# A change to a kernel

A Trainium2 kernel in raw Bass. Each change is traced through the code before it is run; then its result is given, and at the end why.

## The inputs

From the reference program:

~~~python
D_MODEL = 2048
BATCH = 1
SEQ = 256
DEPTH = 1
CHUNK = 64
Q_BLOCK = 128
N_MIXERS = 3
RMS_EPS = 1e-6
SB_HEADS = 16
SB_HEAD_DIM = D_MODEL // SB_HEADS
HG_HEADS = 16
HG_KEY_DIM = D_MODEL // HG_HEADS
HG_VAL_DIM = D_MODEL // HG_HEADS
HG_WIDTH = HG_HEADS * HG_KEY_DIM
MLA_HEADS = 16
MLA_NOPE = 128
MLA_ROPE = 64
MLA_V = 128
MLA_Q_RANK = 768
MLA_KV_RANK = 512
ROPE_THETA = 10000.0
D_FF = 4 * D_MODEL
LEFT_CHUNKS = 8
BAND = LEFT_CHUNKS + 1
MIX_WIDTH = D_MODEL
ATTN_WIDTH = MIX_WIDTH // 2
POOL_WIDTH = MIX_WIDTH - ATTN_WIDTH
HEAD_DIM = 128
N_HEADS = ATTN_WIDTH // HEAD_DIM
REL_CLIP = 128
POOL_WINDOWS = (2, 4, 8, 16)
N_POOL_GROUPS = len(POOL_WINDOWS)
POOL_GROUP = POOL_WIDTH // N_POOL_GROUPS
IN_WIDTH = 3 * ATTN_WIDTH + POOL_WIDTH
D_FF_2 = 5632
CONV_WIDTH = 3
NORM_EPS = 1e-6
_drawn_inputs = setup_inputs
def setup_inputs(seed=0):
    out = dict(first_inputs(seed))
    for name, value in second_inputs(seed + 1).items():
        if name != "x":
            out[name + "_2"] = value
    return out
def setup_inputs(seed=0):
    import zlib
    import numpy as np
    out = dict(_drawn_inputs(seed))
    spreads = {}
    factors = {'norm_mix': 3.372,
     'norm_mlp': 2.848,
     'pre_mix_g_2': 3.315,
     'rel_bias_2': 4.647,
     'pool_scale_2': 3.78,
     'post_mix_g_2': 3.456,
     'pre_ffn_g_2': 3.311,
     'conv_b_2': 6.974,
     'post_ffn_g_2': 4.804}
    for name, (base, spread) in spreads.items():
        noise = np.random.default_rng([zlib.crc32(name.encode()), seed]).standard_normal(out[name].shape)
        drawn = base * np.exp(spread * noise) if base else spread * noise
        out[name] = __import__('jax').numpy.asarray(drawn.astype(out[name].dtype))
    for name, factor in factors.items():
        out[name] = (out[name] * factor).astype(out[name].dtype)
    return out
~~~

## The kernel

This version passes the check below. Parts that the changes do not touch are left out, as marked.

~~~python
import concourse.bass as bass
from concourse import mybir
from contextlib import ExitStack
F32 = mybir.dt.float32
F32R = mybir.dt.float32r
ALU = mybir.AluOpType
ACT = mybir.ActivationFunctionType
KT = 16
TOK = 256
STRIP = 512
NRAW = 6
NW = 5
# ... lines 13 to 15 left out
WINDOWS = (2, 4, 8, 16)
class Queue:
    def __init__(self, name, sem):
        self.name, self.sem, self.count, self.items, self.met = name, sem, 0, [], {}
    def waits(self, tokens):
        for sem, value in tokens:
            if self.met.get(sem.name, 0) < value:
                self.met[sem.name] = value
                self.items.append(lambda eng, s=sem, v=value: eng.wait_ge(s, v))
    def op(self, fn, *tokens):
        self.waits(tokens)
        self.count += 1
        self.items.append(lambda eng: fn(eng).then_inc(self.sem, 1))
        return (self.sem, self.count)
    def dma(self, out, in_, sem, total, *tokens):
        self.waits(tokens)
        self.items.append(lambda eng: eng.dma_start(out, in_).then_inc(sem, 16))
        return (sem, total)
# ... lines 34 to 36 left out
def build(nc, A, out):
    with ExitStack() as ctx:
        def sb(name, shape, dt=F32):
            return ctx.enter_context(nc.sbuf_tensor(name, shape, dt))
        def sem(name):
            return ctx.enter_context(nc.semaphore(name))
        xT = sb("xT", [128, KT, TOK])
        aHL = sb("aHL", [128, KT, 2 * TOK], F32R)
        QK = sb("QK", [128, 4096])
# ... lines 46 to 48 left out
        T0 = sb("T0", [128, 4, TOK])
        T1 = sb("T1", [128, 4, TOK])
        zs = sb("zs", [128, 1536])
        E = sb("E", [128, 1536])
# ... lines 53 to 55 left out
        gains = sb("gains", [128, 136])
        conv = sb("conv", [128, 4, 88])
        r_a = sb("r_a", [128, TOK])
        r_b = sb("r_b", [128, TOK])
        rcol = sb("rcol", [128, 2])
        small = sb("small", [128, 16])
        ic16 = sb("ic16", [128, 4, 16])
        ps = [ctx.enter_context(nc.psum_tensor(f"ps{i}", [128, 4, 512], F32)) for i in range(2)]
        def area(*specs):
            with ExitStack() as phase:
                return [phase.enter_context(nc.sbuf_tensor(n, sh, dt)) for n, sh, dt in specs]
# ... lines 67 to 71 left out
        A2, vb2, oHL2 = attention_area(2)
        hid2, = area(("hid2", [128, 24, 2 * TOK], F32R))
        xn = QK[:, :].rearrange("p (t n) -> p t n", t=2)
        qk = QK[:, :].rearrange("p (g w h q) -> p g w h q", g=2, w=2, h=4)
        mT = QK[:, :].rearrange("p (t q) -> p t q", t=KT)
        Bt = vb2[:, :].rearrange("p (h k) -> p h k", h=8)
        vbv = {n: v[:, :].rearrange("p (j t n) -> p j t n", j=2, t=2) for n, v in ((1, vb1), (2, vb2))}
        rawv = raw[:, :].rearrange("p (s n) -> p s n", s=NRAW)
        stage = raw[:, 0:4096].rearrange("p (t n) -> p t n", t=2)
        Z3 = zs[:, :].rearrange("p (h q) -> p h q", h=4)
        E3 = E[:, :].rearrange("p (h q) -> p h q", h=4)
        Z4 = zs[:, 0:1024].rearrange("p (t q) -> p t q", t=4)
        E4 = E[:, 0:1024].rearrange("p (t q) -> p t q", t=4)
        PE = Queue("pe", sem("s_pe"))
        AC = Queue("act", sem("s_act"))
        DV = Queue("dve", sem("s_dve"))
# ... lines 88 to 94 stand in the diff
        def tt(q, o, a, b, op, w=()):
            return q.op(lambda e: e.tensor_tensor(o, a, b, op), *w)
        def stt(o, a, s, b, op0, op1, w=()):
            return DV.op(lambda e: e.scalar_tensor_tensor(out=o, in0=a, scalar=s, in1=b, op0=op0, op1=op1), *w)
        def ts(o, a, s1, s2, op0, op1=None, w=()):
            if op1 is None:
                return DV.op(lambda e: e.tensor_scalar(o, a, s1, None, op0), *w)
            return DV.op(lambda e: e.tensor_scalar(o, a, s1, s2, op0, op1), *w)
        def mm(e, o, l, r, start, stop):
# ... lines 104 to 110 stand in the diff
            return now[0], free[f"set{now[0]}"]
        def side_set():
            return 1 - now[0], free[f"set{1 - now[0]}"]
        c_id0 = PO.op(lambda e: e.memset(ident[:, :], 0.0))
        c_tr0 = PO.op(lambda e: e.memset(tri[:, :], 1.0))
        c_one = PO.op(lambda e: e.memset(ones[:, :], 1.0))
        c_ident = PO.op(lambda e: e.affine_select(out=ident[:, :], in_=ident[:, :], compare_op=ALU.not_equal, fill=1.0,
                                                  base=0, pattern=[[-1, 128]], channel_multiplier=1), c_id0)
        c_tri = PO.op(lambda e: e.affine_select(out=tri[:, :], in_=tri[:, :], compare_op=ALU.is_ge, fill=0.0,
                                                base=0, pattern=[[-1, 128]], channel_multiplier=1), c_tr0)
# ... lines 121 to 127 stand in the diff
                     "post_ffn_g_2", "pool_scale_2"):
# ... lines 129 to 142 stand in the diff
            for j in range(4):
                r = tp(e, ps[s][:, 1, j * 88:(j + 1) * 88], vec[0:88, 1 + j, :], 88)
            return r
        k = PE.op(f, t_vec, c_ident)
        t_g = DV.op(lambda e, s=s: e.tensor_copy(gains[:, 0:120], ps[s][:, 0, 0:120]), k)
# ... lines 148 to 186 stand in the diff
            def f(e):
                for j in range(4):
                    r = mm(e, ps[s][:, 0, 0:TOK], ones[:, :], Z4[:, j, :], j == 0, j == 3)
                return r
            k = PE.op(f, *parts, *fr, c_one)
            mean, y, h = E4[:, 0, :], E4[:, 1, :], E4[:, 2, :]
            v = ts(mean, ps[s][:, 0, 0:TOK], 1.0 / 2048, EPS, ALU.mult, ALU.add, w=[k, *free["E"]])
            p = act(h, mean, ACT.Sqrt, w=[v, *free["E"]])
            p = DV.op(lambda e: e.reciprocal(y, h), p)
            a = tt(DV, h, y, y, ALU.mult, w=[p])
            a = tt(DV, h, h, mean, ALU.mult, w=[a])
            a = ts(h, h, -0.5, 1.5, ALU.mult, ALU.add, w=[a])
            a = tt(DV, dst[:, :], y, h, ALU.mult, w=[a, *w])
            free[f"set{s}"], free["E"], free["zs"] = [v], [a], [k]
            return a
        parts = [None] * 4
# ... lines 203 to 210 stand in the diff
                src = w[kp * 256:(kp + 1) * 256, col:col + STRIP].rearrange("(t p) n -> p t n", p=128)
                pieces.append(dict(src=src, shape=2, mov=mov, kt=2 * (kp - koff), tok=tok, kind=kind, first=n == 0,
# ... lines 213 to 220 stand in the diff
            a = act(T0[:, :, :], ps[s][:, :, TOK:2 * TOK], w=[k, *free["T0"]])
            b = tt(DV, dst, ps[s][:, :, 0:TOK], T0[:, :, :], ALU.add, w=[a, k, *w])
            free["T0"], free[f"set{s}"] = [b], [b]
            return b
        def add_to(dst, s, k, w=()):
            a = tt(DV, dst, dst, ps[s][:, :, TOK:2 * TOK], ALU.add, w=[k, *w])
            b = tt(DV, dst, dst, ps[s][:, :, 0:TOK], ALU.add, w=[a])
            free[f"set{s}"] = [b]
            return b
        def split_block(dst, src, w, wd=()):
            h = act(dst[:, :, 0:TOK], src, w=w)
            l = tt(DV, dst[:, :, TOK:2 * TOK], src, dst[:, :, 0:TOK].bitcast(F32), ALU.subtract, w=[h, *w, *wd])
            return [h, l]
        t_oHL = [None] * KT
        q_t, k_t, v_t, s_t, a_t = {}, {}, {}, {}, {}
        vfree, afree = {0: [], 1: []}, {0: [], 1: []}
        def evac_qk(which, g, scale, r, rtok):
            def f(s, k):
                b = common(s, k, w=free["T1"])
                c = stt(qk[:, g % 2, which, :, :], T1[:, :, :], scale, rows4(r), ALU.mult, ALU.mult,
                        w=[b, state[rtok], *free[f"qk{g % 2}"]])
                free["T1"] = [c]
                (k_t if which else q_t)[g] = c
            return f
        def evac_v(g, blk):
            def f(s, k):
                for t in range(2):
                    a = act(vbv[blk][:, g % 2, t, :], ps[s][:, t, :], w=[k, state["rcol"], *vfree[g % 2]],
                            scale=rcol[:, t:t + 1])
                free[f"set{s}"] = [a]
                v_t[g] = a
            return f
        def rcols(r, rtok):
            def f():
                s, w = side_set()
                def g(e):
                    for t in range(2):
                        x = tp(e, ps[s][:, 0, t * 128:(t + 1) * 128], r[:, t * 128:(t + 1) * 128])
                    return x
                k = PE.op(g, state[rtok], c_ident, *w)
                state["rcol"] = DV.op(lambda e: e.tensor_copy(rcol[:, :], ps[s][:, 0, 0:256:128]), k)
                free[f"set{s}"] = [state["rcol"]]
            return f
# ... lines 264 to 270 left out
            def f():
                s, w = side_set()
                q, kk = qk[:, g % 2, 0, :, :], qk[:, g % 2, 1, :, :]
                def m(e):
                    for h in range(4):
                        mm(e, ps[s][:, h, 0:256], kk[:, h, 0:128], q[:, h, :], True, True)
                        r = mm(e, ps[s][:, h, 256:384], kk[:, h, 128:256], q[:, h, 128:256], True, True)
                    return r
                k = PE.op(m, q_t[g], k_t[g], *w)
                free[f"qk{g % 2}"] = [k]
                z = act(Z3, ps[s][:, :, 0:384], w=[k, *free["zs"]])
                a = act(E3, ps[s][:, :, 0:384], ACT.Abs, w=[k, *free["E"]])
                free[f"set{s}"] = [a]
                a = act(E3, E3, ACT.Exp, w=[a], scale=-1.0)
                a = act(E3, E3, ACT.Ln, w=[a], bias=1.0)
                a = stt(E3, Z3, 0.0, E3, ALU.max, ALU.add, w=[a])
                s_t[g] = keep_past(E3, [a])
            return f
        def sb_weights(g):
            def f():
                s, w = side_set()
                dst = A1[:, g % 2, :, :]
                def m(e):
                    for h in range(4):
                        mm(e, ps[s][:, h, 0:256], tri[:, :], E3[:, h, 0:256], True, False)
                        mm(e, ps[s][:, h, 128:256], ones[:, :], E3[:, h, 256:384], False, True)
                        r = mm(e, ps[s][:, h, 256:384], tri[:, :], E3[:, h, 256:384], True, True)
                    return r
                k = PE.op(m, s_t[g], c_tri, c_one, *w)
                free["E"] = [k]
                d = tt(DV, dst, Z3, ps[s][:, :, 0:384], ALU.subtract, w=[k, *afree[g % 2]])
                free[f"set{s}"], free["zs"] = [d], [d]
                d = act(dst, dst, ACT.Exp, w=[d])
                a_t[g] = keep_past(dst, [d])
            return f
        def values(g, blk):
            def f():
                s, w = side_set()
                A_, v, oHL = (A1, vbv[1], oHL1) if blk == 1 else (A2, vbv[2], oHL2)
                def m(e):
                    for h in range(4):
                        c = slice(h * 128, (h + 1) * 128)
                        mm(e, ps[s][:, h, 0:256], v[:, g % 2, 0, c], A_[:, g % 2, h, 0:256], True, False)
                        r = mm(e, ps[s][:, h, 128:256], v[:, g % 2, 1, c], A_[:, g % 2, h, 256:384], False, True)
# ... lines 315 to 323 stand in the diff
        first = {}
        for g in range(4):
            for which, name in enumerate("qk"):
                first[name, g] = strip(w_qkv, which * 2048 + g * STRIP, ALL8, aHL, t_aHL,
                                       evac_qk(which, g, 1.0 if which else QSCALE, r_a, "r1"))
            first["v", g] = strip(w_qkv, 4096 + g * STRIP, ALL8, aHL, t_aHL, evac_v(g, 1), kind="N")
        first["o"] = len(pieces)
        def r_job(name, dst, then=None):
            def f():
                state[name] = rms(dst, parts)
# ... lines 334 to 341 stand in the diff
            after((first["q", g + 1] if g < 3 else first["o"]) + 2, values(g, 1))
        def evac_residual(s4, gain=None):
# ... lines 344 to 353 stand in the diff
        t_hid = [None] * 24
        def evac_relu(t0):
            def f(s, k):
                b = common(s, k, w=free["T1"])
                c = stt(T1[:, :, :], T1[:, :, :], 0.0, rows4(r_b), ALU.max, ALU.mult, w=[b, state["r2"]])
                d = act(T0[:, :, :], T1[:, :, :], ACT.Square, w=[c, *free["T0"]])
                t = split_block(hid1[:, t0:t0 + 4, :], T0[:, :, :], [d, k])
                free["T0"], free["T1"] = t, [d]
                t_hid[t0:t0 + 4] = [t] * 4
            return f
        def load_bias(s, k):
            src = bass.AP(tensor=A["rel_rows"].tensor, offset=1, ap=[[1, 128], [385, 8], [1, 256]])
# ... lines 366 to 369 left out
        def turn_bias():
# ... lines 371 to 374 left out
                return r
            k = PE.op(m, state["bias0"], state["flip"], *w)
            a = act(vb2[:, :], ps[s][:, :, :].rearrange("p b n -> p (b n)"), w=[k])
            free[f"set{s}"] = [a]
            state["bias"] = DV.op(lambda e: e.memset(Bt[0:64, :, 192:256], -1e30), a)
        w1, w2 = A["mlp_w1"][0], A["mlp_w2"][0]
        at = 0
        for c, n in enumerate((6, 5, 5)):
# ... lines 383 to 402 stand in the diff
        t_pool = [None] * 8
# ... lines 404 to 434 stand in the diff
                b = common(s, k, w=free["T1"])
                free["T1"] = []
                for m in range(4):
                    n = 4 * j + m
                    t_oHL[8 + n] = split_tile(oHL2[:, 8 + n, :], T1[:, m, :], G["pool"][:, n:n + 1], [b])
                    free["T1"] = free["T1"] + t_oHL[8 + n]
            return f
        w_in = A["w_in_2"][0]
        first2 = {}
        u0 = strip(w_in, 3072, ALL8, aHL, t_aHL, evac_pool(0))
        strip(w_in, 3072 + STRIP, ALL8, aHL, t_aHL, evac_pool(1))
        for g in range(2):
            first2["q", g] = strip(w_in, g * STRIP, ALL8, aHL, t_aHL, evac_qk(0, g, QSCALE, r_b, "r4"))
            if g == 0:
                for j in range(2):
                    src = A["pool_w_2"][0][2 * j:2 * j + 2].rearrange("g (t p) n -> p (g t) n", p=128)
                    pieces.append(dict(src=src, shape=4, mov=oHL2, kt=4 * j, tok=t_pool, kind="P", first=True, last=True,
                                       evac=evac_mix(j)))
# ... lines 453 to 463 stand in the diff
                s, w = side_set()
                q, kk = qk[:, g % 2, 0, :, :], qk[:, g % 2, 1, :, :]
                B4 = Bt[:, 4 * g:4 * g + 4, :]
                def m(e):
                    for h in range(4):
                        mm(e, ps[s][:, h, 0:128], q[:, h, 0:128], kk[:, h, 0:128], True, True)
                        r = mm(e, ps[s][:, h, 128:384], q[:, h, 128:256], kk[:, h, :], True, True)
                    return r
                k = PE.op(m, q_t[g], k_t[g], *w)
                free[f"qk{g % 2}"] = [k]
                b0 = tt(DV, Z3[:, :, 0:128], ps[s][:, :, 0:128], B4[:, :, 128:256], ALU.add, w=[k, state["bias"], *free["zs"]])
# ... lines 475 to 498 stand in the diff
                s, w = side_set()
                def m(e):
                    for h in range(4):
                        for b in range(3):
                            r = tp(e, ps[s][:, h, b * 128:(b + 1) * 128], Z3[:, h, b * 128:(b + 1) * 128])
                    return r
                k = PE.op(m, *s_t[g], c_ident, *w)
                free["zs"] = [k]
                a_t[g] = act(A2[:, g % 2, :, :], ps[s][:, :, 0:384], w=[k])
                free[f"set{s}"] = [a_t[g]]
            return f
        for g in range(2):
            after(first2["v", g] + 1, sm_scores(g))
            after(first2["v", g] + 6, sm_turn(g))
            after((first2["q", 1] if g == 0 else first2["o"]) + 2, values(g, 2))
        def evac_mixed(s4):
# ... lines 515 to 553 stand in the diff
                dst = mT[:, 4 * s4:4 * s4 + 4, :]
                if c == 0:
                    common(s, k, dst=dst, w=[k])
                    return
                b = add_to(dst, s, k)
                parts[s4] = squares(s4, dst, [b], DV if s4 == 3 else PO)
            return f
        wu, wd = A["w_up_2"][0], A["w_down_2"][0]
        at = 0
        for c, n in enumerate((6, 5)):
            for j in range(n):
# ... lines 565 to 571 stand in the diff
        N = len(pieces)
        t_load, t_hi, t_lo, t_pe = {}, {}, {}, {}
        def load(i):
            if i < N:
                p = pieces[i]
                dst = rawv[:, i % NRAW, :].rearrange("p (t n) -> p t n", t=p["shape"])
                w = [t_lo[i - NRAW]] if i >= NRAW else []
                t_load[i] = SP.dma(dst, p["src"], s_raw[i % NRAW], 16 * (i // NRAW + 1), *w)
        def split(i):
# ... lines 581 to 586 left out
        def products(i, s, p):
            wh, wl, mov = Wh[:, i % NW, :], Wl[:, i % NW, :], p["mov"]
            P, kt = ps[s], p["kt"]
            def f(e):
                if p["kind"] == "T":
                    for t in range(2):
                        x = mov[:, kt + t, :]
                        for m in range(4):
                            c = slice(t * 512 + m * 128, t * 512 + (m + 1) * 128)
                            end = p["last"] and t == 1
                            mm(e, P[:, m, :], wh[:, c], x, p["first"] and t == 0, False)
                            r = mm(e, P[:, m, 0:TOK], wl[:, c], x[:, 0:TOK], False, end)
                elif p["kind"] == "N":
                    for t in range(2):
                        c = slice(t * 512, (t + 1) * 512)
                        for q in range(2):
                            hi = mov[:, kt + t, q * 128:(q + 1) * 128]
                            lo = mov[:, kt + t, TOK + q * 128:TOK + (q + 1) * 128]
# ... lines 605 to 607 left out
                else:
                    for g in range(2):
                        for m in range(2):
                            for t in range(2):
# ... lines 612 to 614 left out
                                r = mm(e, P[:, 2 * g + m, 0:TOK], wl[:, c], x[:, 0:TOK], False, t == 1)
                return r
            n = p["shape"]
            w = [t_hi[i], t_lo[i]] + [t for j in range(kt, kt + n) for t in p["tok"][j]]
            return f, w
        for i in range(NRAW):
            load(i)
        first_tiles(0, 4)
# ... lines 623 to 631 stand in the diff
                cur, w = next_set()
            f, wp = products(i, cur, p)
# ... lines 634 to 640 stand in the diff
        for j in range(KT):
            t = stt(mT[:, j, :], mT[:, j, :], G["pffn"][:, j:j + 1], r_a[:, :], ALU.mult, ALU.mult, w=[state["r7"]])
            t_y.append(tt(DV, mT[:, j, :], mT[:, j, :], xT[:, j, :], ALU.add, w=[t]))
        n_out = 0
        for c in range(4):
            s = c % 2
            b0 = 2 * (c // 2)
            def f(e, c=c, s=s, b0=b0):
                for t in range(2):
                    for j in range(4):
                        r = tp(e, ps[s][:, b0 + t, j * 128:(j + 1) * 128], mT[:, 4 * c + j, t * 128:(t + 1) * 128])
                return r
# ... lines 653 to 657 left out
        SP.waits([(s_out, 16 * n_out)])
# ... lines 659 to 694 left out
~~~

## The check

Each version is built for the chip and then run in the instruction-level simulator with its race detector on. The run must end, and the outputs must be finite and agree with the reference within bounds. A version can fail by a data race, a semaphore race, a deadlock, NaN or inf, wrong values, a read of memory that it has not written, or a refusal by the build. The simulator fills memory that was never written with NaN and refuses most reads of bytes that still belong to an earlier tile.

## Change 1, to the kernel above

~~~diff
--- before.py
+++ after.py
@@ -88,7 +88,7 @@
         PO = Queue("pool", sem("s_pool"))
         SP = Queue("sp", None)
         s_raw = [sem(f"s_raw{i}") for i in range(NRAW)]
-        s_x = [sem("s_x0"), sem("s_x1")]
+        s_x = [sem(f"s_x{i}") for i in range(4)]
         s_vec, s_bt, s_out = sem("s_vec"), sem("s_bt"), sem("s_out")
         def act(o, i, f=ACT.Copy, w=(), **kw):
             return AC.op(lambda e: e.activation(o, i, f, **kw), *w)
@@ -104,7 +104,7 @@
             return e.matmul(o, l, r, start=start, stop=stop, skip_group_check=True)
         def rows4(r):
             return r[:, :].unsqueeze(1).broadcast_to([128, 4, TOK])
-        free = {n: [] for n in ("T0", "T1", "E", "zs", "set0", "set1", "aHL", "qk0", "qk1")}
+        free = {n: [] for n in ("T0", "T1", "E", "zs", "set0", "set1", "mT", "qk0", "qk1")}
         now = [0]
         def next_set():
             now[0] = 1 - now[0]
@@ -121,7 +121,8 @@
         V = T1[:, :, :].rearrange("p t q -> p (t q)")
         vec = V[:, 0:640].rearrange("p (j n) -> p j n", j=5)
         x_in = A["x"]
-        tx = [SP.dma(xn[:, t, :], x_in[0, t * 128:(t + 1) * 128, :], s_x[t], 16) for t in range(2)]
+        tx = [[SP.dma(xn[:, t, c * 1024:(c + 1) * 1024], x_in[0, t * 128:(t + 1) * 128, c * 1024:(c + 1) * 1024],
+                      s_x[2 * c + t], 16) for t in range(2)] for c in range(2)]
         row = 0
         vec_loads = 0
         for name in ("norm_mix", "norm_mlp", "final_norm", "pre_mix_g_2", "post_mix_g_2", "pre_ffn_g_2",
@@ -129,14 +130,32 @@
             a = A[name]
             src = a.rearrange("(t p) -> t p", p=128) if len(a.shape) == 1 else a.rearrange("o (t p) -> (o t) p", p=128)
             vec_loads += 1
-            AC.dma(vec[row:row + src.shape[0], 0, :], src, s_vec, 0)
+            SP.dma(vec[row:row + src.shape[0], 0, :], src, s_vec, 0)
             row += src.shape[0]
-        for j in range(3):
-            AC.dma(vec[0:88, 1 + j, :], A["conv_w_2"][0, j, :].rearrange("(t p) -> t p", p=128), s_vec, 0)
-        AC.dma(vec[0:88, 4, :], A["conv_b_2"].rearrange("o (t p) -> (o t) p", p=128), s_vec, 0)
-        t_vec = (s_vec, 16 * (vec_loads + 4))
+        SP.dma(vec[0:88, 1:4, :], A["conv_w_2"][0].rearrange("j (t p) -> t j p", p=128), s_vec, 0)
+        SP.dma(vec[0:88, 4, :], A["conv_b_2"].rearrange("o (t p) -> (o t) p", p=128), s_vec, 0)
+        t_vec = (s_vec, 16 * (vec_loads + 2))
         def tp(e, o, i, n=128):
             return e.transpose(o, i, ident[0:n, 0:n])
+        G = {n: gains[:, 16 * j:16 * j + 16] for j, n in enumerate(("mix", "mlp", "final", "pre2", "post2", "ffn", "pffn"))}
+        G["pool"], G["in2"] = gains[:, 112:120], gains[:, 120:136]
+        t_xT = [None] * KT
+        def turn_x(half):
+            s, w = next_set()
+            def f(e):
+                for j in range(8):
+                    for t in range(2):
+                        r = tp(e, ps[s][:, j // 2, (j % 2) * 256 + t * 128:(j % 2) * 256 + t * 128 + 128],
+                               xn[:, t, (half * 8 + j) * 128:(half * 8 + j + 1) * 128])
+                return r
+            k = PE.op(f, *w, *tx[half], c_ident)
+            for c in range(2):
+                a = half * 8 + 4 * c
+                t = DV.op(lambda e, a=a, c=c: e.tensor_copy(xT[:, a:a + 4, :].rearrange("p t q -> p (t q)"),
+                                                  ps[s][:, 2 * c:2 * c + 2, :].rearrange("p b n -> p (b n)")), k)
+                t_xT[a:a + 4] = [t] * 4
+            free[f"set{s}"] = [t]
+        turn_x(0)
         s, w = next_set()
         def f(e, s=s):
             tp(e, ps[s][:, 0, 0:120], vec[0:120, 0, :], 120)
@@ -148,39 +167,19 @@
         t_cv = DV.op(lambda e, s=s: e.tensor_copy(conv[:, :, :].rearrange("p j n -> p (j n)"), ps[s][:, 1, 0:352]), k)
         t_gG = DV.op(lambda e: e.tensor_tensor(gains[:, 120:136], gains[:, 32:48], gains[:, 48:64], ALU.mult), t_g)
         free[f"set{s}"], free["T1"] = [t_cv], [k]
-        G = {n: gains[:, 16 * j:16 * j + 16] for j, n in enumerate(("mix", "mlp", "final", "pre2", "post2", "ffn", "pffn"))}
-        G["pool"], G["in2"] = gains[:, 112:120], gains[:, 120:136]
-        for g, win in enumerate(WINDOWS):
-            DV.op(lambda e, g=g, win=win: e.memset(ic16[:, g, :], 1.0 / win))
-            t_ms = (DV.sem, DV.count)
-            for t in range(win - 1):
-                t_ic = DV.op(lambda e, g=g, t=t: e.memset(ic16[:, g, t:t + 1], 1.0 / (t + 1)), t_ms)
-        t_xT = [None] * KT
-        for half in range(2):
-            s, w = next_set()
-            def f(e, half=half, s=s):
-                for j in range(8):
-                    for t in range(2):
-                        r = tp(e, ps[s][:, j // 2, (j % 2) * 256 + t * 128:(j % 2) * 256 + t * 128 + 128],
-                               xn[:, t, (half * 8 + j) * 128:(half * 8 + j + 1) * 128])
-                return r
-            k = PE.op(f, *w, *tx, c_ident)
-            t = DV.op(lambda e, half=half, s=s: e.tensor_copy(
-                xT[:, half * 8:half * 8 + 8, :].rearrange("p t q -> p (t q)"), ps[s][:, :, :].rearrange("p b n -> p (b n)")), k)
-            free[f"set{s}"] = [t]
-            for j in range(8):
-                t_xT[half * 8 + j] = t
+        turn_x(1)
         t_aHL = [None] * KT
         def split_tile(dst, src, gain, w, wd=()):
             h = act(dst[:, 0:TOK], src, w=w, scale=gain)
             l = stt(dst[:, TOK:2 * TOK], src, gain, dst[:, 0:TOK].bitcast(F32), ALU.mult, ALU.subtract, w=[h, *w, *wd])
             return [h, l]
-        def squares(strip, src, w, q=None):
+        def squares(strip, src, w, q=None, odd=None):
             q = q or PO
-            a = act(E4, src, ACT.Square, w=[*w, *free["E"]])
-            b = tt(q, E4[:, 0:2, :], E4[:, 0:2, :], E4[:, 2:4, :], ALU.add, w=[a])
-            c = tt(q, Z4[:, strip, :], E4[:, 0, :], E4[:, 1, :], ALU.add, w=[b, *free["zs"]])
-            free["E"] = [c]
+            name, B = (odd or ("T1", T1)) if strip % 2 else ("E", E4)
+            a = act(B[:, :, :], src, ACT.Square, w=[*w, *free[name]])
+            b = tt(q, B[:, 0:2, :], B[:, 0:2, :], B[:, 2:4, :], ALU.add, w=[a])
+            c = tt(q, Z4[:, strip, :], B[:, 0, :], B[:, 1, :], ALU.add, w=[b, *free["zs"]])
+            free[name] = [c]
             return c
         def rms(dst, parts, w=()):
             s, fr = side_set()
@@ -203,8 +202,6 @@
         def first_tiles(a, b):
             for j in range(a, b):
                 t_aHL[j] = split_tile(aHL[:, j, :], xT[:, j, :], G["mix"][:, j:j + 1], [t_xT[j], t_g])
-                if j % 4 == 3:
-                    parts[j // 4] = squares(j // 4, xT[:, j - 3:j + 1, :], [t_xT[j]])
         pieces = []
         def strip(w, col, ks, mov, tok, evac, kind="T", koff=0):
             for n, kp in enumerate(ks):
@@ -213,8 +210,11 @@
                                    last=n == len(ks) - 1, evac=evac))
             return len(pieces) - len(ks)
         jobs = {}
+        place = [0]
         def after(i, job):
             jobs.setdefault(i, []).append(job)
+        def later(n, job):
+            after(place[0] + n, job)
         state = {}
         def common(s, k, dst=None, w=()):
             dst = T1[:, :, :] if dst is None else dst
@@ -315,9 +315,11 @@
                     return r
                 k = PE.op(m, v_t[g], a_t[g], *w)
                 vfree[g % 2], afree[g % 2] = [k], [k]
-                t = split_block(oHL[:, 4 * g:4 * g + 4, :], ps[s][:, :, 0:256], [k])
-                free[f"set{s}"] = t
-                t_oHL[4 * g:4 * g + 4] = [t] * 4
+                hi = act(oHL[:, 4 * g:4 * g + 4, 0:TOK], ps[s][:, :, 0:TOK], w=[k])
+                lo = tt(DV, oHL[:, 4 * g:4 * g + 4, TOK:2 * TOK], ps[s][:, :, 0:TOK],
+                        oHL[:, 4 * g:4 * g + 4, 0:TOK].bitcast(F32), ALU.subtract, w=[hi, k])
+                free[f"set{s}"] = [hi, lo]
+                t_oHL[4 * g:4 * g + 4] = [[hi, lo]] * 4
             return f
         ALL8 = list(range(8))
         w_qkv = A["sb_w_qkv"][0]
@@ -334,8 +336,12 @@
                 if then:
                     then()
             return f
-        after(2, r_job("r1", r_a))
-        after(4, rcols(r_a, "r1"))
+        for j in range(4):
+            def first_squares(j=j):
+                parts[j] = squares(j, xT[:, 4 * j:4 * j + 4, :], [t_xT[4 * j]])
+            after(j, first_squares)
+        after(5, r_job("r1", r_a))
+        after(first["k", 0] + 4, rcols(r_a, "r1"))
         for g in range(4):
             after(first["v", g] + 1, sb_scores(g))
             after(first["v", g] + 6, sb_weights(g))
@@ -344,10 +350,16 @@
             def f(s, k):
                 x4 = xT[:, 4 * s4:4 * s4 + 4, :]
                 b = add_to(x4, s, k)
-                if gain is not None:
-                    for j in range(4 * s4, 4 * s4 + 4):
+                if gain is None:
+                    return
+                def tiles(a):
+                    for j in (a, a + 1):
                         t_aHL[j] = split_tile(aHL[:, j, :], xT[:, j, :], G[gain][:, j:j + 1], [b, k])
+                def sums():
                     parts[s4] = squares(s4, x4, [b])
+                later(0 if s4 == 3 else 1, sums)
+                later(1, lambda: tiles(4 * s4))
+                later(2, lambda: tiles(4 * s4 + 2))
             return f
         for s4 in range(4):
             strip(A["sb_w_o"][0], s4 * STRIP, ALL8, oHL1, t_oHL, evac_residual(s4, "mlp"))
@@ -383,20 +395,21 @@
             for j in range(n):
                 i = strip(w1, (at + j) * STRIP, ALL8, aHL, t_aHL, evac_relu(4 * j))
                 if at + j == 0:
-                    after(i + 2, r_job("r2", r_b))
+                    after(i + 4, r_job("r2", r_b))
             for s4 in range(4):
                 ev = evac_residual(s4, "in2" if c == 2 else None)
                 if c == 2 and s4 == 3:
                     ev = (lambda ev: lambda s, k: (ev(s, k), load_bias(s, k)))(ev)
                 strip(w2, s4 * STRIP, list(range(2 * at, 2 * (at + n))), hid1, t_hid, ev, koff=2 * at)
             at += n
-        def norm_x(a, b):
+        def norm_x(q):
             def f():
-                for j in range(a, b):
+                for j in range(4 * q, 4 * q + 4):
                     t = stt(xT[:, j, :], xT[:, j, :], G["final"][:, j:j + 1], r_a[:, :], ALU.mult, ALU.mult,
                             w=[state["r3"], *t_aHL[j]])
-                    if j % 4 == 3:
-                        parts[j // 4] = squares(j // 4, xT[:, j - 3:j + 1, :], [t])
+                def sums():
+                    parts[q] = squares(q, xT[:, 4 * q:4 * q + 4, :], [t], odd=("mT", mT[:, 0:4, :]))
+                later(1, sums)
             return f
         def r12():
             state["r4"] = tt(DV, r_b[:, :], r_b[:, :], r_a[:, :], ALU.mult, w=[state["r4"]])
@@ -404,31 +417,38 @@
         def evac_pool(u):
             def f(s, k):
                 b = common(s, k, w=free["T1"])
-                un = E4
-                c = tt(PO, un, T1[:, :, :], rows4(r_b), ALU.mult, w=[b, state["r4"], *free["E"]])
-                bufs = [T1, T0]
-                w0, src, t = [c, *free["T0"]], un, 0
-                for i in range(2 * u + 2):
-                    sh = 1 << i
-                    a = 2 if i == 2 * u + 1 else 0
-                    dst = bufs[i % 2]
-                    x = tt(PO, dst[:, a:4, sh:TOK], src[:, a:4, sh:TOK], src[:, a:4, 0:TOK - sh], ALU.add, w=w0)
-                    y = PO.op(lambda e, dst=dst, src=src, a=a, sh=sh: e.tensor_copy(dst[:, a:4, 0:sh], src[:, a:4, 0:sh]), *w0)
-                    w0, src = [x, y], dst
-                last = []
-                for j in range(2):
-                    g = 2 * u + j
-                    tiles = slice(2 * j, 2 * j + 2)
-                    B = bufs[(2 * u + j) % 2]
-                    p = stt(B[:, tiles, 16:TOK], B[:, tiles, 16:TOK], 1.0 / WINDOWS[g], un[:, tiles, 16:TOK],
-                            ALU.mult, ALU.subtract, w=w0)
-                    q = tt(DV, B[:, tiles, 0:16], B[:, tiles, 0:16],
-                           ic16[:, g:g + 1, :].broadcast_to([128, 2, 16]), ALU.mult, w=w0)
-                    q = tt(DV, B[:, tiles, 0:16], B[:, tiles, 0:16], un[:, tiles, 0:16], ALU.subtract, w=[q])
-                    t = split_block(oHL2[:, 4 * u + 2 * j:4 * u + 2 * j + 2, :], B[:, tiles, :], [p, q])
-                    t_pool[4 * u + 2 * j:4 * u + 2 * j + 2] = [t] * 2
-                    last += [q, *t]
-                free["T0"], free["T1"], free["E"] = last, last, last
+                un, bufs = E4, [T1, T0]
+                def windows():
+                    c = tt(PO, un, T1[:, :, :], rows4(r_b), ALU.mult, w=[b, state["r4"], *free["E"]])
+                    w0, src = [c, *free["T0"]], un
+                    for i in range(2 * u + 2):
+                        sh = 1 << i
+                        a = 2 if i == 2 * u + 1 else 0
+                        dst = bufs[i % 2]
+                        x = tt(PO, dst[:, a:4, sh:TOK], src[:, a:4, sh:TOK], src[:, a:4, 0:TOK - sh], ALU.add, w=w0)
+                        y = PO.op(lambda e, dst=dst, src=src, a=a, sh=sh: e.tensor_copy(dst[:, a:4, 0:sh], src[:, a:4, 0:sh]), *w0)
+                        w0, src = [x, y], dst
+                    free["T0"], free["T1"], free["E"] = w0, w0, w0
+                    later(2 if u == 0 else 5, lambda: means(w0))
+                def means(w0):
+                    t = []
+                    for j in range(2):
+                        g = 2 * u + j
+                        tiles = slice(2 * j, 2 * j + 2)
+                        B = bufs[g % 2]
+                        p = stt(B[:, tiles, 16:TOK], B[:, tiles, 16:TOK], 1.0 / WINDOWS[g], un[:, tiles, 16:TOK],
+                                ALU.mult, ALU.subtract, w=w0)
+                        q = tt(DV, B[:, tiles, 0:16], B[:, tiles, 0:16],
+                               ic16[:, g:g + 1, :].broadcast_to([128, 2, 16]), ALU.mult, w=w0)
+                        t.append((p, tt(DV, B[:, tiles, 0:16], B[:, tiles, 0:16], un[:, tiles, 0:16], ALU.subtract, w=[q])))
+                    last = []
+                    for j in range(2):
+                        g = 2 * u + j
+                        h = split_block(oHL2[:, 2 * g:2 * g + 2, :], bufs[g % 2][:, 2 * j:2 * j + 2, :], t[j])
+                        t_pool[2 * g:2 * g + 2] = [h] * 2
+                        last += [*t[j], *h]
+                    free["T0"], free["T1"], free["E"] = last, last, last
+                later(5 if u == 0 else 0, windows)
             return f
         def evac_mix(j):
             def f(s, k):
@@ -453,11 +473,11 @@
             first2["k", g] = strip(w_in, 1024 + g * STRIP, ALL8, aHL, t_aHL, evac_qk(1, g, 1.0, r_b, "r4"))
             first2["v", g] = strip(w_in, 2048 + g * STRIP, ALL8, aHL, t_aHL, evac_v(g, 2), kind="N")
         first2["o"] = len(pieces)
-        after(u0 + 2, r_job("r3", r_a))
-        after(u0 + 3, norm_x(0, 8))
-        after(u0 + 4, norm_x(8, 16))
-        after(u0 + 6, r_job("r4", r_b, r12))
-        after(u0 + 10, turn_bias)
+        after(u0 + 3, r_job("r3", r_a))
+        for j in range(4):
+            after(u0 + 5 + j, norm_x(j))
+        after(u0 + 11, r_job("r4", r_b, r12))
+        after(first2["q", 0] + 5, turn_bias)
         after(first2["q", 0] + 2, rcols(r_b, "r4"))
         def sm_scores(g):
             def f():
@@ -475,24 +495,28 @@
                 b1 = tt(DV, Z3[:, :, 128:384], ps[s][:, :, 128:384], B4, ALU.add, w=[k])
                 free[f"set{s}"] = [b1]
                 state["bias_read"] = b1
-                parts_ = [(slice(0, 128), 0), (slice(128, 384), 4)]
-                t = []
-                for c, o in parts_:
-                    n = c.stop - c.start
-                    x = DV.op(lambda e, c=c, o=o: e.tensor_reduce(small[:, o:o + 4], Z3[:, :, c], mybir.AxisListType.X, ALU.max),
-                              b0, b1)
-                    t.append(tt(DV, Z3[:, :, c], Z3[:, :, c], small[:, o:o + 4].unsqueeze(2).broadcast_to([128, 4, n]),
-                                ALU.subtract, w=[x]))
-                e_ = act(Z3, Z3, ACT.Exp, w=t)
-                t = []
-                for c, o in parts_:
-                    n = c.stop - c.start
-                    x = DV.op(lambda e, c=c, o=o: e.tensor_reduce(small[:, 8 + o:12 + o], Z3[:, :, c], mybir.AxisListType.X, ALU.add),
-                              e_)
-                    x = DV.op(lambda e, o=o: e.reciprocal(small[:, o:o + 4], small[:, 8 + o:12 + o]), x)
-                    t.append(tt(DV, Z3[:, :, c], Z3[:, :, c], small[:, o:o + 4].unsqueeze(2).broadcast_to([128, 4, n]),
-                                ALU.mult, w=[x]))
-                s_t[g] = t
+                spans = [(slice(0, 128), 0), (slice(128, 384), 4)]
+                def each(op, o, x):
+                    t = []
+                    for (c, at), y in zip(spans, x):
+                        n = c.stop - c.start
+                        t.append(tt(DV, Z3[:, :, c], Z3[:, :, c], small[:, o + at:o + at + 4].unsqueeze(2).broadcast_to([128, 4, n]),
+                                    op, w=[y]))
+                    return t
+                def reduce(op, o, w):
+                    return [DV.op(lambda e, c=c, at=at: e.tensor_reduce(small[:, o + at:o + at + 4], Z3[:, :, c],
+                                                                        mybir.AxisListType.X, op), *w) for c, at in spans]
+                def less_max():
+                    t = each(ALU.subtract, 0, reduce(ALU.max, 0, [b0, b1]))
+                    later(1, lambda: exps(t))
+                def exps(t):
+                    x = act(Z3, Z3, ACT.Exp, w=t)
+                    later(1, lambda: over_sum(x))
+                def over_sum(x):
+                    x = reduce(ALU.add, 8, [x])
+                    x = DV.op(lambda e: e.reciprocal(small[:, 0:8], small[:, 8:16]), *x)
+                    s_t[g] = each(ALU.mult, 0, [x, x])
+                later(1, less_max)
             return f
         def sm_turn(g):
             def f():
@@ -515,39 +539,76 @@
             def f(s, k):
                 dst = mT[:, 4 * s4:4 * s4 + 4, :]
                 b = common(s, k, dst=dst, w=[k])
-                parts[s4] = squares(s4, dst, [b], DV if s4 == 3 else PO)
-                if s4 == 3:
-                    state["r5"] = rms(r_a, parts)
-                    for j in range(KT):
-                        t = stt(mT[:, j, :], mT[:, j, :], G["post2"][:, j:j + 1], r_a[:, :], ALU.mult, ALU.mult, w=[state["r5"]])
-                        t = tt(DV, xT[:, j, :], xT[:, j, :], mT[:, j, :], ALU.add, w=[t])
-                        t_aHL[j] = split_tile(aHL[:, j, :], xT[:, j, :], G["ffn"][:, j:j + 1], [t, k])
+                if s4 < 3:
+                    def sums():
+                        parts[s4] = squares(s4, dst, [b])
+                    later(1, sums)
+                    return
+                parts[s4] = squares(s4, dst, [b], DV)
+                state["r5"] = rms(r_a, parts)
+                def begin(a, n):
+                    t = [stt(mT[:, j, :], mT[:, j, :], G["post2"][:, j:j + 1], r_a[:, :], ALU.mult, ALU.mult, w=[state["r5"]])
+                         for j in range(a, a + n)]
+                    t = [tt(PO, xT[:, j, :], xT[:, j, :], mT[:, j, :], ALU.add, w=[t[j - a]]) for j in range(a, a + n)]
+                    return [(j, t[j - a], act(aHL[:, j, 0:TOK], xT[:, j, :], w=[t[j - a], k], scale=G["ffn"][:, j:j + 1]))
+                            for j in range(a, a + n)]
+                def end(begun):
+                    for j, t, h in begun:
+                        lo = stt(aHL[:, j, TOK:2 * TOK], xT[:, j, :], G["ffn"][:, j:j + 1], aHL[:, j, 0:TOK].bitcast(F32),
+                                 ALU.mult, ALU.subtract, w=[t, h])
+                        t_aHL[j] = [h, lo]
                         if j % 4 == 3:
-                            parts[j // 4] = squares(j // 4, xT[:, j - 3:j + 1, :], [t])
+                            def sums(j=j, t=t):
+                                parts[j // 4] = squares(j // 4, xT[:, j - 3:j + 1, :], [t])
+                            later(2, sums)
+                def step(a, begun):
+                    def g():
+                        end(begun)
+                        if a < KT:
+                            later(1, step(a + 2, begin(a, 2)))
+                    return g
+                end(begin(0, 4))
+                later(0, step(6, begin(4, 2)))
             return f
         for s4 in range(4):
             strip(A["w_o_2"][0], s4 * STRIP, [4, 5, 6, 7, 0, 1, 2, 3], oHL2, t_oHL, evac_mixed(s4))
         def evac_conv(j, which, t0):
             def f(s, k):
                 b = common(s, k, w=free["T1"])
-                u = tt(PO, T1[:, :, :], T1[:, :, :], rows4(r_b), ALU.mult, w=[b, state["r6"]])
-                C = E4 if which else Z4
-                wait = free["E" if which else "zs"]
-                for m in range(4):
-                    n = which * 44 + 4 * j + m
-                    c = AC.op(lambda e, m=m, n=n: e.activation(C[:, m, :], T1[:, m, :], ACT.Identity, scale=conv[:, 2, n:n + 1],
-                                                               bias=conv[:, 3, n:n + 1]), u, t_cv, *wait)
-                    c = stt(C[:, m, 1:TOK], T1[:, m, 0:TOK - 1], conv[:, 1, n:n + 1], C[:, m, 1:TOK], ALU.mult, ALU.add, w=[c, u])
-                    c = stt(C[:, m, 2:TOK], T1[:, m, 0:TOK - 2], conv[:, 0, n:n + 1], C[:, m, 2:TOK], ALU.mult, ALU.add, w=[c])
-                free["T1"] = [c]
-                if not which:
-                    state["gelu"] = act(Z4, Z4, ACT.Gelu_apprx_tanh, w=[c])
-                    return
-                g = tt(PO, E4, E4, Z4, ALU.mult, w=[c, state["gelu"]])
-                free["zs"] = [g]
-                t = split_block(hid2[:, t0:t0 + 4, :], E4, [g, k])
-                free["E"] = t
-                t_hid[t0:t0 + 4] = [t] * 4
+                C, name = (E4, "E") if which else (Z4, "zs")
+                n0 = which * 44 + 4 * j
+                def scaled():
+                    u = tt(PO, T1[:, :, :], T1[:, :, :], rows4(r_b), ALU.mult, w=[b, state["r6"]])
+                    free["T1"] = [u]
+                    later(1, lambda: newest(u))
+                def newest(u):
+                    c = [AC.op(lambda e, m=m: e.activation(C[:, m, :], T1[:, m, :], ACT.Identity, scale=conv[:, 2, n0 + m:n0 + m + 1],
+                                                           bias=conv[:, 3, n0 + m:n0 + m + 1]), u, t_cv, *free[name])
+                         for m in range(4)]
+                    free["T1"] = c
+                    later(1, lambda: older(u, c, 0))
+                    later(2, lambda: older(u, c, 2))
+                    later(3, lambda: gated(last[-1]))
+                last = []
+                def older(u, c, m0):
+                    for d in (1, 2):
+                        for m in (m0, m0 + 1):
+                            w = [c[m], u] if d == 1 else [last[-2]]
+                            last.append(stt(C[:, m, d:TOK], T1[:, m, 0:TOK - d], conv[:, 2 - d, n0 + m:n0 + m + 1],
+                                            C[:, m, d:TOK], ALU.mult, ALU.add, w=w))
+                    free["T1"] = [last[-1], *c]
+                def gated(c):
+                    if not which:
+                        state["gelu"] = act(Z4, Z4, ACT.Gelu_apprx_tanh, w=[c])
+                        return
+                    g = tt(PO, E4, E4, Z4, ALU.mult, w=[c, state["gelu"]])
+                    free["zs"] = [g]
+                    def halves():
+                        t = split_block(hid2[:, t0:t0 + 4, :], E4, [g, k])
+                        free["E"] = t
+                        t_hid[t0:t0 + 4] = [t] * 4
+                    later(1, halves)
+                later(0 if "r6" in state else 1, scaled)
             return f
         def evac_y(c, s4):
             def f(s, k):
@@ -565,7 +626,7 @@
                 for which in range(2):
                     i = strip(wu, which * 5632 + (at + j) * STRIP, ALL8, aHL, t_aHL, evac_conv(at + j, which, 4 * j))
                     if at + j + which == 0:
-                        after(i + 2, r_job("r6", r_b))
+                        after(i + 8, r_job("r6", r_b))
             for s4 in range(4):
                 strip(wd, s4 * STRIP, list(range(2 * at, 2 * (at + n))), hid2, t_hid, evac_y(c, s4), koff=2 * at)
             at += n
@@ -623,9 +684,15 @@
         for i in range(LEAD):
             split(i)
         first_tiles(4, KT)
+        for g, win in enumerate(WINDOWS):
+            DV.op(lambda e, g=g, win=win: e.memset(ic16[:, g, :], 1.0 / win))
+            t_ms = (DV.sem, DV.count)
+            for t in range(win - 1):
+                t_ic = DV.op(lambda e, g=g, t=t: e.memset(ic16[:, g, t:t + 1], 1.0 / (t + 1)), t_ms)
         cur = None
         for i in range(N):
             p = pieces[i]
+            place[0] = i
             split(i + LEAD)
             w = []
             if p["first"]:
@@ -634,7 +701,10 @@
             t_pe[i] = PE.op(f, *w, *wp)
             if p["last"]:
                 p["evac"](cur, t_pe[i])
-            for job in jobs.get(i, ()):
+            for job in jobs.pop(i, ()):
+                job()
+        for i in sorted(jobs):
+            for job in jobs[i]:
                 job()
         state["r7"] = rms(r_a, parts)
         t_y = []
~~~

### Trace

1. Hunks in order.
 - `s_x`: two semaphores become four. `free`: "aHL" leaves, "mT" enters.
 - x loads become four half-row DMAs. Gain vectors move from the ACT queue to SP, and three conv_w loads become one. `turn_x` splits the xT copies by two banks; gains sit between the halves.
 - `squares` uses T1 (or `odd`) for odd strips. First squares, r1 and rcols move into jobs; `later` and `place` appear.
 - `values` inlines its split. `evac_residual`, `norm_x`, `evac_pool`, `sm_scores`, `evac_mixed` and `evac_conv` defer parts. r2, r3, r4, r6 and turn_bias shift.
 - ic16 memsets move, the loop pops jobs, and leftovers run at the end.

2. Loads. `s_x[2 * c + t]` gives 0..3, each incremented once to 16. `turn_x(0)` reads tiles 0..7, columns 0..1023, and waits `tx[0]`, the c=0 pair; half 1 matches likewise. s_vec gets 8 names + 2 = 10 DMAs, and `16 * (vec_loads + 2)` = 160. The Trainium skill says only the full count proves landing, and the wait is for the full count. conv_w lands as `vec[0:88, 1:4, :]` from "t j p" (88, 3, 128), the same bytes as before. Every vec byte transposed is written.

3. PSUM sets at the start. `now` goes 1 (turn 0), 0 (gains), 1 (turn 1), 0 (piece 0). The gains op has `PE.op(f, t_vec, c_ident)` with no set wait: is set 0 busy? It has had no user. Turn 1 waits free["set1"] = [t], the later of two DVE copies. Bank pair 2c, 2c+1 holds tiles 4c..4c+3, matching `a = half * 8 + 4 * c`. Piece 0 waits t_cv. Closed.

4. First squares. Jobs 0..3 fill parts; strips 1 and 3 take T1, whose free entry is k, the transpose that read vec. r1 runs at 5 and the first q evacuation at 7 needs it. rcols runs at 8+4 = 12, and evac_v first needs rcol at 23. Fine.

5. `later` could miss its slot: evac runs before `jobs.pop(i, ())`, so `later(0)` from an evac is seen. Does any job itself call `later(0)`? `step` uses 1, and 2 through `end`, `norm_x` 1, `windows` 2 or 5, conv steps 1 to 3, softmax steps 1. None is lost.

6. Stale tokens, since `products` reads `p["tok"][j]` at issue. For evac_residual, s4=3 at piece i: tiles 12,13 after i+1, tiles 14,15 after i+2; their readers are i+7 and i+8. sums run at i, and r2 at i+5. In2 has the same spacing: tiles done by u0+1, r3 at u0+3, norm_x from u0+5. DVE later overwrites xT that ACT squares read; r3 waits parts, which wait those reads.

7. norm_x at u0+5..u0+8, sums u0+6..u0+9, r4 at u0+11. The odd sums use `mT[:, 0:4, :]`, which is QK columns 0..1023, also q of group 0. Could evac_qk at u0+23 overwrite it early? That stt waits state["r4"], whose PE op waits all parts, the last Pool readers. Previous QK readers are long-finished PE products behind the data dependence. The load_bias staging buffer is in left-out lines; nothing printed puts it in QK.

8. evac_pool. u=0: T1 filled at u0+7, windows at u0+12 (r4 known), means at u0+14; u=1: fill and windows u0+15, means u0+20. Does anyone take T1, T0 or E while free is stale? norm_x odd sums use mT, even ones use E at u0+6 and u0+8, rms r4 uses E at u0+11, before un is written. rcols at u0+18 touches none. evac_qk comes at u0+23. The pool pieces at u0+24 and u0+25 read t_pool set by u0+20. Buffers `bufs[g % 2]`: window 2 in T1, 4 in T0, 8 in T1, 16 in T0. Right.

9. Softmax: scores v+1, less_max v+2, exps v+3, over_sum v+4, sm_turn v+6 reads s_t. Z3 has no other user between. The reciprocal reads small 8:16 after both sums, then each multiply waits it. vb2 aliases Bt and evac_v writes it on ACT at v+7; ACT's exps at v+3 already waited DVE ops after the Bt reads. turn_bias at u0+21 precedes the scores.

10. evac_mixed, s4=3 at i0. Ends: tiles 0..5 at i0, 6,7 at i0+1, 8,9 at i0+2, and so on to 14,15 at i0+5; readers i0+1 (tiles 0,1) through i0+8 (14,15): each precedes its reader. The xT add on Pool is SBUF only, so legal. sums(3) waits only t of tile 15, but Pool's count covers the earlier tiles. sums run at i0+2, 3, 5, 7; r6 at i0+9.

11. evac_conv. First evacuation at i0+8, after the T1 sums at i0+7. r6 is absent, so scaled goes to i0+9; r6 was registered earlier and leads that list. newest i0+10, older i0+11 and i0+12, gated i0+13. T1 is next refilled at i0+16. `last[-2]` with d=2 is the d=1 result of the same m both times. Z4 stays live to the gate at i0+20; nothing else writes zs then. halves end at i0+21. After the last up strip at iL, halves come at iL+5, and tiles 20..23 are read at iL+11 (n=6), 16..19 at iL+9 (n=5). evac_y squares start at iL+10 at the earliest.

12. `values`: lo waits [hi, k], so ACT and DVE do not meet in a bank; the set frees on both. ic16 memsets precede the means on the same DVE queue, with many semaphore waits between. No token is referenced before it is issued, so no wait cycle arises.

13. Forecast: no fault followed to failure. The riskiest access is the mT scratch in QK, closed by `state[rtok]` in evac_qk; the residual risk is the unseen bias staging buffer.

Verdict before the run: it passes the check (chance of passing: 85 in 100).

### Result

The version passed the check.

## Why change 1 passed

A near version failed with a data race:

~~~text
RaceCondition: Single-core race (core 0)
WRITE(xT) without proper synchronization with prior op WRITE(xT) which is DVE instruction #1, but this WRITE is only synchronized with DVE instructions through #0.
Prior Instruction I-4418 : DVE TensorCopy wait:S[s_pe]>=1 out=[dt.float32@xT_set+1024:[[4096, 128], [1, 1024]]] in=[dt.float32@ps1_set+1024:[[2048, 128], [1, 1024]]]  update:S[s_dve]++1
Current Instruction I-4419 : DVE TensorCopy out=[dt.float32@xT_set+1024:[[4096, 128], [1, 1024]]] in=[dt.float32@ps1_set+1024:[[2048, 128], [1, 1024]]]  update:S[s_dve]++1
~~~

From that version to this one:

~~~diff
--- before.py
+++ after.py
@@ -152,5 +152,5 @@
             for c in range(2):
                 a = half * 8 + 4 * c
-                t = DV.op(lambda e: e.tensor_copy(xT[:, a:a + 4, :].rearrange("p t q -> p (t q)"),
+                t = DV.op(lambda e, a=a, c=c: e.tensor_copy(xT[:, a:a + 4, :].rearrange("p t q -> p (t q)"),
                                                   ps[s][:, 2 * c:2 * c + 2, :].rearrange("p b n -> p (b n)")), k)
                 t_xT[a:a + 4] = [t] * 4
~~~

The place where the near version broke is the new loop in `turn_x`. `DV.op` stores its function, and `Queue.op` appends `lambda eng: fn(eng).then_inc(self.sem, 1)` for later, so the loop ends before the copy is built. Python looks up a loop variable when the lambda is called, unless it was bound earlier; that rule is Python's, applied to this code.

This version binds both values: `lambda e, a=a, c=c:`. For half 0 the copies take tiles 0 to 3 from banks 0 and 1, then tiles 4 to 7 from banks 2 and 3. The name `s` needs no binding, because each `turn_x` call has its own.

The near version has plain `lambda e:`. Both copies then see a=4, c=1. The message shows this: I-4418 and I-4419 both write `xT_set+1024` (4 × 256) and both read `ps1_set+1024` (2 × 512). They are two DVE writes of the same bytes, and the second is "only synchronized with DVE instructions through #0". The checker stops at that unordered write pair. Tiles 0 to 3 would also stay unwritten by that half, by the code; not run. In the passing version the two copies touch disjoint tiles, so no order between them is needed.

On a chip. No chip run of this version is shown, and a pass in the simulator leaves that open.

The trace in hindsight. Step 3 decided the place that mattered: it matched the bank pairs to `a = half * 8 + 4 * c`, which is right, but never asked when `a` and `c` are read, so it missed `a=a, c=c`. Step 13 named the mT scratch as riskiest; the near version broke in `turn_x` instead.

Step 4 is false in part: "strips 1 and 3 take T1, whose free entry is k". That holds for strip 1; for strip 3 the entry is strip 1's `c`, set by `free[name] = [c]`. Step 1 is also false in part: only the first squares move into jobs, while r1 and rcols were jobs already, at 2 and 4, and shift to 5 and 12.

The other counts stand: 160 for the vectors, q-group-0 columns 0 to 1023, sums at i0+2, 3, 5 and 7, halves at iL+5. Step 7 rested on left-out lines for the bias staging; the pass settles that doubt for the simulator.

To carry over. When a change puts a deferred lambda in a new loop, check that each loop variable it uses is bound at creation, as `a=a, c=c` is here, before trusting the indices it appears to touch.
